# A change to a kernel

A Trainium2 kernel in Tile. Each change is traced through the code before it is run; then its result is given, and at the end why.

## The inputs

From the reference program:

~~~python
D_MODEL = 1024
BATCH = 1
SEQ = 512
DEPTH = 2
MLA_HEADS = 8
MLA_NOPE_DIM = 128
MLA_ROPE_DIM = 64
MLA_V_DIM = 128
MLA_Q_RANK = 384
MLA_KV_RANK = 256
ROPE_THETA = 10000.0
SWA_Q_HEADS = 16
SWA_KV_HEADS = 4
SWA_HEAD_DIM = 64
WINDOW = 128
REL_BUCKETS = 32
REL_MAX_DIST = 128
D_FF = 4 * D_MODEL
BLOCK = 128
LN_EPS = 1e-5
RMS_EPS = 1e-6
kernel_name = 'yoco_mla_swa_sink_t5_deepnorm'
_drawn_inputs = setup_inputs
def setup_inputs(seed: int = 0) -> dict:
    key = jax.random.key(seed)
    ks = jax.random.split(key, 20)
    n_a = DEPTH // 2
    n_b = DEPTH - n_a
    beta = (8 * DEPTH) ** -0.25
    f32 = jnp.float32
    def nrm(k, shape, fan_in, gain=1.0):
        return jax.random.normal(k, shape, f32) * (gain * fan_in ** -0.5)
    in_w = MLA_Q_RANK + MLA_KV_RANK + MLA_ROPE_DIM
    kv_k = nrm(ks[8], (D_MODEL, 1, SWA_KV_HEADS * SWA_HEAD_DIM), D_MODEL)
    kv_v = nrm(ks[9], (D_MODEL, 1, SWA_KV_HEADS * SWA_HEAD_DIM), D_MODEL, beta)
    return {
        'x': jax.random.normal(ks[0], (BATCH, SEQ, D_MODEL), f32),
        'mla_w_in': nrm(ks[1], (n_a, D_MODEL, in_w), D_MODEL),
        'mla_g_q': 1.0 + 0.05 * jax.random.normal(ks[2], (n_a, MLA_Q_RANK), f32),
        'mla_g_kv': 1.0 + 0.05 * jax.random.normal(ks[3], (n_a, MLA_KV_RANK), f32),
        'mla_w_uq': nrm(ks[4], (n_a, MLA_Q_RANK, MLA_HEADS, MLA_NOPE_DIM + MLA_ROPE_DIM), MLA_Q_RANK),
        'mla_w_uk': nrm(ks[5], (n_a, MLA_KV_RANK, MLA_HEADS, MLA_NOPE_DIM), MLA_KV_RANK),
        'mla_w_uv': nrm(ks[6], (n_a, MLA_KV_RANK, MLA_HEADS, MLA_V_DIM), MLA_KV_RANK, beta),
        'mla_w_o': nrm(ks[7], (n_a, MLA_HEADS * MLA_V_DIM, D_MODEL), MLA_HEADS * MLA_V_DIM, beta),
        'kv_w_shared': jnp.concatenate([kv_k, kv_v], axis=1).reshape(D_MODEL, 2 * SWA_KV_HEADS * SWA_HEAD_DIM),
        'swa_w_q': nrm(ks[10], (n_b, D_MODEL, SWA_Q_HEADS * SWA_HEAD_DIM), D_MODEL),
        'swa_sinks': 0.5 * jax.random.normal(ks[11], (n_b, SWA_Q_HEADS), f32),
        'swa_w_o': nrm(ks[12], (n_b, SWA_Q_HEADS * SWA_HEAD_DIM, D_MODEL), SWA_Q_HEADS * SWA_HEAD_DIM, beta),
        'rel_bias': 0.5 * jax.random.normal(ks[13], (REL_BUCKETS, SWA_Q_HEADS), f32),
        'mlp_w_up': nrm(ks[14], (DEPTH, D_MODEL, D_FF), D_MODEL),
        'mlp_w_down': nrm(ks[15], (DEPTH, D_FF, D_MODEL), D_FF, beta),
        'ln_mix_g': 1.0 + 0.05 * jax.random.normal(ks[16], (DEPTH, D_MODEL), f32),
        'ln_mix_b': 0.02 * jax.random.normal(ks[17], (DEPTH, D_MODEL), f32),
        'ln_mlp_g': 1.0 + 0.05 * jax.random.normal(ks[18], (DEPTH, D_MODEL), f32),
        'ln_mlp_b': 0.02 * jax.random.normal(ks[19], (DEPTH, D_MODEL), f32),
    }
def setup_inputs(seed=0):
    import zlib
    import numpy as np
    out = dict(_drawn_inputs(seed))
    spreads = {}
    factors = {'mla_g_q': 8.0, 'mla_g_kv': 8.0, 'mla_w_uk': 2.722, 'swa_sinks': 22.926, 'rel_bias': 4.223}
    for name, (base, spread) in spreads.items():
        noise = np.random.default_rng([zlib.crc32(name.encode()), seed]).standard_normal(out[name].shape)
        drawn = base * np.exp(spread * noise) if base else spread * noise
        out[name] = __import__('jax').numpy.asarray(drawn.astype(out[name].dtype))
    for name, factor in factors.items():
        out[name] = (out[name] * factor).astype(out[name].dtype)
    return out
~~~

## The kernel

This version passes the check below. Parts that the changes do not touch are left out, as marked.

~~~python
import math
from contextlib import ExitStack
import numpy as np
import concourse.bass as bass
from concourse import mybir
F32 = mybir.dt.float32
F32R = mybir.dt.float32r
AF = mybir.ActivationFunctionType
ALU = mybir.AluOpType
PSUM = bass.MemoryType.PSUM
DRAM = bass.MemoryType.DRAM
P = 128
D = 1024
S = 512
NT = S // P
KD = D // P
QR, KVR = 384, 256
H = 8
NOPE, ROPE = 128, 64
FF = 4096
NFF = 4
SQH, SKVH, SHD = 16, 4, 64
GRP = SQH // SKVH
ALPHA = math.sqrt(2.0)
MLA_SCALE = (NOPE + ROPE) ** -0.5
SWA_SCALE = SHD ** -0.5
NEG = -3.0e38
LN_EPS, RMS_EPS = 1e-5, 1e-6
BANDW = 384
POOL_O, POOL_SO = (0, 2), (0, 1, 2)
# ... lines 31 to 37 stand in the diff
def build(tc, nc, io, out):
    with ExitStack() as top:
        cp = top.enter_context(tc.tile_pool(name="cp", bufs=1))
        wp = top.enter_context(tc.tile_pool(name="wp", bufs=1))
        xp = top.enter_context(tc.tile_pool(name="xp", bufs=1))
        sp = top.enter_context(tc.tile_pool(name="sp", bufs=1))
        ps = top.enter_context(tc.tile_pool(name="ps", bufs=1, space=PSUM))
        dr = top.enter_context(tc.tile_pool(name="dr", bufs=1, space=DRAM))
        n_names = [0]
        lo, hi = slice(0, 64), slice(64, 128)
        def nm(s):
            n_names[0] += 1
            return f"{s}_{n_names[0]}"
        def bank(cols=512, tag="mm", bufs=6):
            return ps.tile([P, cols], F32, tag=tag, bufs=bufs, name=nm(tag), padded_shape=[P, 512])
        def tbank():
            return bank(512, "tr", 2)
        def f32(ap):
            return ap.bitcast(F32)
        def split(dst_h, dst_l, src, engine=None, keep=False):
            high = nc.scalar.activation(dst_h, src, AF.Copy)
            if keep:
                pe(high)
            low = (engine or nc.vector).tensor_sub(dst_l, src, f32(dst_h))
            if pinned[0] and engine in (None, nc.vector):
                pe(low)
            return high, low
        def behind(pair):
            both = ExitStack()
            for ins in pair or ():
# ... lines 68 to 71 left out
        pinned = [False]
        def pin(ins):
            if pinned[0]:
                pe(ins)
        def group(dst, pairs, first=True, last=True, **kw):
            for i, (st, mv) in enumerate(pairs):
                pe(nc.tensor.matmul(
                    dst, st, mv, start=first and i == 0, stop=last and i == len(pairs) - 1, **kw
                ))
        def three(sh, sl, mh, ml):
            return [(sh, mh), (sh, ml), (sl, mh)]
        stream, off_ring = [], []
        fetchers, at_hand, fetched = {}, {}, set()
        def tiles_of_weights(aside=None):
            if aside:
                return aside()
            wh = wp.tile([P, 1024], F32R, tag="wh", bufs=4, name=nm("wh"))
            wl = wp.tile([P, 1024], F32R, tag="wl", bufs=4, name=nm("wl"))
            return wh, wl
        def raw_tile():
            return wp.tile([P, 1024], F32, tag="raw", bufs=2, name=nm("raw"))
        def queue(name, ap, low=nc.vector):
            index = len(stream)
            def make(pieces=1, between=None):
                cols = ap.shape[-1]
                raw = at_hand.pop(index) if index in at_hand else raw_tile()
                wh, wl = tiles_of_weights()
                for j in range(pieces):
                    c = slice(j * cols // pieces, (j + 1) * cols // pieces)
                    if between:
                        between(j)
                    if index not in fetched:
                        pe(nc.sync.dma_start(raw[:, c], ap[:, c]))
                    split(wh[:, c], wl[:, c], raw[:, c], low)
                return wh, wl
            def fetch(raw):
                at_hand[index] = raw
                fetched.add(index)
                pe(nc.sync.dma_start(raw[:, : ap.shape[-1]], ap))
            fetchers[index] = fetch
            stream.append((name, make))
            off_ring.append(False)
        def aside_of(i):
            mp = mlp_pool[0]
            if i == 3:
                return [mp.tile([P, 1024], F32R, tag=tag, bufs=1, name=nm("w_" + tag)) for tag in ("a11", "a21")]
            tag, bufs = (("fac", 3), ("quada", 1), ("quadb", 1))[i]
# ... lines 119 to 125 stand in the diff
                    if (key, a) == ("U", "a"):
                        quads[a] = xp.tile([P, 4, 512], F32, tag="xt", bufs=8, name=nm("wq"))
                    elif (key, a) == ("U", "b"):
                        quads[a] = xtok.tile([P, 4, 512], F32, tag="gb", bufs=1, name=nm("wq"))
                    else:
                        quads[a] = mlp_pool[0].tile([P, 4, 512], F32, tag="quad" + a, bufs=1, name=nm("wq"))
                return quads[a][:, 2 * jp : 2 * jp + 2, :]
            def flat(ap):
# ... lines 134 to 141 stand in the diff
            def loaded(a, jp, at, *more, aside=None):
                pe(nc.sync.dma_start(half(a, jp), chunk(*at, jp)))
                return grown(a, jp, *more, aside=aside)
            def alone(jp, aside=None):
                raw = raw_tile()
                pe(nc.sync.dma_start(raw.rearrange("p (a b) -> p a b", a=2), chunk(1, 0, jp)))
                wh, wl = tiles_of_weights(aside)
                split(wh, wl, raw)
                return wh, wl
            of = {
# ... lines 152 to 158 stand in the diff
            }
            def add(n, asides=(None, None)):
                for jp, aside in enumerate(asides):
                    make = (lambda jp=jp, aside=aside: of[n](jp, aside)) if aside else (lambda jp=jp: of[n](jp))
                    stream.append((name, make))
                    off_ring.append(aside is not None)
            return add
        def steps_of():
            rows = [(-1, FIRST_STEPS)] + [(q, STEPS) for q in range(NFF - 2)] + [(NFF - 2, LAST_STEPS)]
            for q, row in rows:
                for x in row.split():
                    yield x[0], q + ("'" in x), int(x[-1])
        for kp in range(4):
            queue("w_kv", io["w_kv"][kp])
        for kp in range(4):
            queue("w_q", io["w_q"][kp])
        queue("w_uv", io["w_uv"][0])
        queue("w_h", io["w_h"][0])
        queue("w_qr", io["w_qr"][0], nc.gpsimd)
        queue("w_qr", io["w_qr"][1][:, 0:512], nc.gpsimd)
        for h in range(1, H):
            if h == 4:
                queue("w_uv", io["w_uv"][1])
            queue("w_h", io["w_h"][h], nc.gpsimd)
        for c in range(8):
            queue("w_o", io["w_o"][c], nc.gpsimd if c in POOL_O else nc.vector)
        holds = []
        def mlp_stream(l):
            holds.append(len(stream) + 1)
            def up(q):
                return lambda r, c, jp: io["up"][
                    l, q * 8 + 4 * c + 2 * jp : q * 8 + 4 * c + 2 * jp + 2, :, r * 512 : (r + 1) * 512
                ].rearrange("c p x -> p c x")
            def down(q):
                return lambda r, c, jp: io["down"][l, q * 8 + 4 * c + 2 * (1 - r) + jp].rearrange(
# ... lines 194 to 207 stand in the diff
        first_sq = len(stream)
        for m in range(8):
            queue("w_sq", io["w_sq"][m], nc.gpsimd if m else nc.vector)
            if m == 0:
                for half_ in range(2):
                    queue("w_v", io["w_v"][half_])
        for c in range(8):
            queue("w_so", io["w_so"][c], nc.gpsimd if c in POOL_SO else nc.vector)
        mlp_stream(1)
        ready = {}
        state = {"next": 0, "at": 0, "hold": 0}
        AHEAD = 4
        def prep(i, *pieces):
            name, make = stream[i]
            ready[i] = (name, *make(*pieces))
        def prepare(n):
            state["hold"] += n
            while state["next"] < state["hold"]:
                prep(state["next"])
                state["next"] += 1
        def weights(name):
            i = state["at"]
            state["at"] += 1
            while state["next"] < len(stream):
                on_ring = len([j for j in range(i, state["next"] + 1) if not off_ring[j]])
                if on_ring > AHEAD or state["next"] >= state["hold"] or (off_ring[state["next"]] and mlp_pool[0] is None):
                    break
                prep(state["next"])
                state["next"] += 1
            got, wh, wl = ready.pop(i)
            assert got == name
            return wh, wl
        def xt_pair():
            hs = [xp.tile([P, 4, S], F32R, tag="xt", bufs=8, name=nm("xth")) for _ in range(2)]
            ls = [xp.tile([P, 4, S], F32R, tag="xt", bufs=8, name=nm("xtl")) for _ in range(2)]
            return hs, ls
        class Feat:
            def __init__(self):
                self.hs, self.ls = xt_pair()
            def h(self, k, cols=slice(0, S)):
                return self.hs[k // 4][:, k % 4, cols]
            def l(self, k, cols=slice(0, S)):
                return self.ls[k // 4][:, k % 4, cols]
            def turn(self, t):
                turn_tokens(t, self)
        zeros = cp.tile([P, P + 512], F32R, name="zeros")
        nc.gpsimd.memset(f32(zeros), 0.0)
        b = bank()
        group(b, [(zeros[:, :P], zeros[:, P:])] * WARM)
        x0 = Feat()
        xraw = [xp.tile([P, 4, S], F32, tag="xt", bufs=8, name=nm("xraw")) for _ in range(2)]
        def load_x(k, n):
            at = k // 4, slice(k % 4, k % 4 + n)
            src = xraw[at[0]][:, at[1], :]
            pe(nc.sync.dma_start(src, io["xT"][:, k : k + n, :]))
            split(x0.hs[at[0]][:, at[1], :], x0.ls[at[0]][:, at[1], :], src)
        state["hold"] = len(stream)
        prep(0, 2, lambda j: load_x(j, 1))
        spare = [xp.tile([P, 2, 1024], F32, tag="xt", bufs=8, name=nm("spare")) for _ in range(2)]
# ... lines 267 to 273 left out
        state["next"] = 4
        ident = cp.tile([P, P], F32, name="ident")
        pe(nc.sync.dma_start(ident, io["ident"]))
        gq = cp.tile([P, 3], F32, name="gq")
        pe(nc.sync.dma_start(gq, io["g_q"]))
        gkv = cp.tile([P, 2], F32, name="gkv")
        pe(nc.sync.dma_start(gkv, io["g_kv"]))
        sink = cp.tile([P, SQH], F32, name="sink")
        pe(nc.sync.dma_start(sink, io["sinks"].partition_broadcast(P)))
        relb = cp.tile([33, SQH], F32, name="relb")
        nc.gpsimd.memset(relb[32:33, :], 1.0)
        small = nc.sync.dma_start(relb[0:32, :], io["rel"])
        pe(small)
        half = cp.tile([P, 1], F32, name="half")
        nc.gpsimd.memset(half, -0.5)
        sink8 = cp.tile([P, SQH], F32, name="sink8")
        nc.vector.tensor_scalar(sink8, sink, 8.0, None, ALU.mult)
        def rsqrt_of(v):
            r = sp.tile([P, 1], F32, tag="rs", bufs=8, name=nm("rs"))
            nc.gpsimd.tensor_tensor(r, v, half, ALU.pow)
            return r
        xs = [None] * NT
        def load_gb(g, b):
            gb = xtok.tile([P, 2, D], F32, tag="gb", bufs=1, name=nm("gb"))
            pe(nc.sync.dma_start(gb[:, 0, :], g.partition_broadcast(P)))
            pe(nc.sync.dma_start(gb[:, 1, :], b.partition_broadcast(P)))
            return gb
        def layer_norm(t, gb, dst):
            x = xs[t]
            mv = sp.tile([P, 2], F32, tag="mv", bufs=4, name=nm("mv"))
            pin(nc.vector.bn_aggr(mv, stats[t]))
            stats[t] = None
            v = sp.tile([P, 1], F32, tag="v", bufs=8, name=nm("v"))
            pin(nc.vector.tensor_scalar(v, mv[:, 1:2], LN_EPS, None, ALU.add))
            r = rsqrt_of(v)
            pin(nc.vector.scalar_tensor_tensor(x, x, mv[:, 0:1], gb[:, 0, :], ALU.subtract, ALU.mult))
            n = 2 if dst is None and t == NT - 1 else 1
            for i in range(n):
                c = slice(i * D // n, (i + 1) * D // n)
                pin(nc.vector.scalar_tensor_tensor(x[:, c], x[:, c], r, gb[:, 1, c], ALU.mult, ALU.add))
                if dst is None:
                    nc.sync.dma_start(out[t * P : (t + 1) * P, c], x[:, c])
        def turn_tokens(t, dst):
            tk = slice(t * P, (t + 1) * P)
            for n in range(2):
                pt = tbank().rearrange("p (a b) -> p a b", a=4)
                for a in range(4):
                    k = n * 4 + a
                    pe(nc.tensor.transpose(pt[:, a, :], xs[t][:, k * P : (k + 1) * P], ident))
# ... lines 323 to 326 left out
            def h(self, k, cols):
                return self.hs[k // 4][:, k % 4, cols]
            def l(self, k, cols):
                return self.ls[k // 4][:, k % 4, cols]
        class TokMajor:
# ... lines 332 to 334 left out
            def group(self, b, t, kp, w, cols=slice(0, 512)):
                tk = slice(t * P, (t + 1) * P)
                wh, wl = w
                for kk in range(2):
                    k, c = 2 * kp + kk, slice(kk * 512 + cols.start, kk * 512 + cols.stop)
                    group(b, three(self.src.h(k, tk), self.src.l(k, tk), wh[:, c], wl[:, c]), k == 0, k == 7)
# ... lines 341 to 349 left out
            def finish(self, gb=None, dst=None, early=None):
                for kp in range(4):
                    for t in range(NT):
                        if (t, kp) not in self.done:
                            self.part(t, kp)
                if gb is not None:
                    gb = gb()
                    ws = [weights(self.name) for _ in range(4)]
                    for t in range(NT):
                        n = 2 if dst is None and t == NT - 1 else 1
                        for i in range(n):
                            c = slice(i * 512 // n, (i + 1) * 512 // n)
                            b = bank(512 // n)
                            for kp in range(4):
                                self.group(b, t, kp, ws[kp], c)
                            pinned[0] = early
                            with tc.high_priority():
                                self.evac(t, slice(512 + c.start, 512 + c.stop), b)
                            pinned[0] = False
                        pinned[0] = early
                        with tc.high_priority():
                            layer_norm(t, gb, dst)
                        if early:
                            prepare(early[t])
                        pinned[0] = False
                        if dst is not None and t in (1, 2):
                            with tc.high_priority():
                                dst.turn(t - 1)
                else:
                    bs = [bank() for _ in range(NT)]
                    for kp in range(4):
                        w = weights(self.name)
                        for t in range(NT):
                            self.group(bs[t], t, kp, w)
                    for t in range(NT):
                        self.evac(t, slice(512, D), bs[t])
# ... lines 386 to 409 left out
        def count(t, c):
            n = 256 if t == NT - 1 else 512
            if stats[t] is None:
                stats[t] = sp.tile([P, D // n, 6], F32, tag="bn", bufs=4, name=nm("bn"), padded_shape=[P, 4, 6])
            for i in range(c.start // n, c.stop // n):
                pin(nc.vector.bn_stats(stats[t][:, i, :], xs[t][:, i * n : (i + 1) * n]))
        def add_scaled(t, c, b):
            pin(nc.vector.scalar_tensor_tensor(xs[t][:, c], xs[t][:, c], ALPHA, b, ALU.mult, ALU.add))
        def add_plain(t, c, b):
            nc.vector.tensor_add(xs[t][:, c], b, xs[t][:, c])
# ... lines 420 to 422 left out
        def add_last(t, c, b):
            add_plain(t, c, b)
            count(t, c)
        def feat_major(src, w, dst, cols=slice(0, S), ks=range(KD)):
            wh, wl = w
# ... lines 428 to 430 left out
        def begin(src, chunks):
            state["hold"] = len(stream)
            ws = [weights(name) for name, _ in chunks]
            for half_ in range(2):
                cols = slice(half_ * 256, half_ * 256 + 256)
                for i, (_, evac) in enumerate(chunks):
                    b = bank(256)
                    early = half_ == 0 and i == len(chunks) - 1
# ... lines 439 to 447 left out
        class Factors:
# ... lines 449 to 452 left out
            def sum(self, n, a11, a12, a21, a22):
                if n == 5:
                    self.a = self.scratch()
                    nc.vector.tensor_sub(self.a, a21, a22)
                    return self.a
                if n == 3:
                    nc.vector.tensor_sub(self.a, self.a, a11)
                    self.b = self.scratch()
                    nc.vector.tensor_add(self.b, a12, self.a)
                    return self.b
                if n == 7:
                    nc.vector.tensor_sub(self.b, a11, a21)
                    return self.b
                return {1: a11, 2: a12, 4: a22, 6: self.a if n == 6 else None}[n]
        class XFactors(Factors):
# ... lines 468 to 471 left out
            def part(self, n, p):
                at = {1: (0, 0), 2: (0, 1), 5: (1, 0), 3: (1, 1), 6: (2, 0), 7: (2, 1), 4: (3, p)}[n]
                tile = (at[0], p if n != 4 else 0)
                if tile not in self.tiles:
                    self.tiles[tile] = xp.tile([P, 2, 4, 256], F32R, tag="xt", bufs=8, name=nm(("xth", "xtl")[p]))
                return self.tiles[tile][:, at[1]]
            def turn(self, t):
                half_, tk = t // 2, slice(t % 2 * P, (t % 2 + 1) * P)
                if t % 2 == 0:
                    self.xf[half_] = self.mp.tile([P, 2, 4, 256], F32R, tag="fac", bufs=3, name=nm("xf"))
                pts = []
                for n in range(2):
                    pt = tbank().rearrange("p (a b) -> p a b", a=4)
                    pts.append(pt)
                    for a in range(4):
                        k = n * 4 + a
                        pe(nc.tensor.transpose(pt[:, a, :], xs[t][:, k * P : (k + 1) * P], ident))
                    if half_ == 0:
                        split(self.part(n + 1, 0)[:, :, tk], self.part(n + 1, 1)[:, :, tk], pt)
                    nc.scalar.activation(f32(self.xf[half_][:, n, :, tk]), pt, AF.Copy)
                if half_ == 1:
                    if t % 2 == 0:
                        self.a = self.scratch()
                    nc.vector.tensor_sub(self.a[:, :, tk], pts[0], f32(self.xf[1][:, 1, :, tk]))
                    split(self.part(5, 0)[:, :, tk], self.part(5, 1)[:, :, tk], self.a[:, :, tk], keep=True)
                if t == NT - 1:
                    state["hold"] = len(stream)
                    quarters = [f32(self.xf[i][:, n]) for i in range(2) for n in range(2)]
                    first = split(self.part(3, 0), self.part(3, 1), self.sum(3, *quarters))
                    with behind(first):
                        for n in (6, 7, 4):
                            split(self.part(n, 0), self.part(n, 1), self.sum(n, *quarters))
                    state["first"] = first
        def mlp(src, gb, dst, mp):
            u2 = [mp.tile([P, 512], F32, name=nm("u2")) for _ in range(2)]
            lows, highs = slice(0, 512), slice(512, D)
            own_bank = {1: 1, 2: 1, 5: 5, 7: 7, 4: 7, 6: 6}
            def take(t, c, b):
                nc.vector.tensor_sub(xs[t][:, c], xs[t][:, c], b)
            class Block:
                def __init__(self, q):
# ... lines 513 to 515 left out
                    self.down = Factors(mp)
                    self.fac = {}
                def bank(self, key, i):
                    if (key, i) not in self.banks:
                        self.banks[key, i] = tbank() if key == ("U", 6) else bank()
                    return self.banks[key, i]
# ... lines 522 to 525 left out
                def up(self, n):
                    w = [weights("up") for _ in range(2)]
                    key = {3: 3}.get(n) or own_bank[n]
                    for j in range(4):
                        b = self.bank(("U", key), j // 2)
                        wh, wl = w[j // 2]
                        for k in range(4):
                            c = slice(j % 2 * 512 + k * P, j % 2 * 512 + (k + 1) * P)
                            group(
                                b[:, j % 2 * 256 : j % 2 * 256 + 256],
                                three(wh[:, c], wl[:, c], src.part(n, 0)[:, k, :], src.part(n, 1)[:, k, :]),
                                n not in (2, 4) and k == 0 and j % 2 == 0, k == 3, skip_group_check=True,
# ... lines 538 to 540 left out
                        if (self.q, j) == (0, 1) and n in (1, 2):
                            with tc.high_priority():
                                src.turn(n + 1)
                def up_out(self, n, i):
                    pairs = slice(2 * i, 2 * i + 2)
                    of = lambda key: self.banks[("U", key), i].rearrange("p (a b) -> p a b", a=2)
                    done = None
                    if n == 1:
                        if i == 0:
                            self.u = self.down.scratch()
                        nc.scalar.activation(self.u[:, pairs], of(1), AF.Copy)
                    elif n == 2:
                        nc.scalar.activation(self.quarter("a12")[:, pairs], of(1), AF.Relu)
                        if i == 1:
                            nc.scalar.activation(self.g["a12"], self.g["a12"], AF.Square)
                    elif n == 6:
                        if i == 0:
                            self.v = self.down.scratch()
                        nc.vector.tensor_add(self.u[:, pairs], of(6), self.u[:, pairs])
                        nc.vector.tensor_sub(self.v[:, pairs], of(5), self.u[:, pairs])
                        done = "a11"
                        nc.vector.tensor_add(self.quarter(done)[:, pairs], of(3), self.v[:, pairs])
                    elif n == 7:
                        done = "a21"
                        nc.vector.tensor_sub(self.quarter(done)[:, pairs], self.v[:, pairs], of(7))
                    elif n == 4:
                        done = "a22"
                        nc.vector.tensor_add(self.quarter(done)[:, pairs], of(7), self.u[:, pairs])
# ... lines 569 to 583 stand in the diff
                    for t in range(2):
                        tk = slice(t * P, (t + 1) * P)
                        b = self.bank(("D", key), t)
                        for m in range(4):
                            wh, wl = w[m // 2]
                            c = slice(m % 2 * 512, (m % 2 + 1) * 512)
                            group(
                                b, three(f[:, 0, m, tk], f[:, 1, m, tk], wh[:, c], wl[:, c]),
                                n not in (2, 3, 4) and m == 0, m == 3, skip_group_check=True,
                            )
                        add = add_scaled if self.q == 0 else add_plain
                        if n == 1 and self.q == 0:
                            nc.vector.tensor_copy(u2[t], b)
                        elif n in (1, 6):
                            nc.vector.tensor_add(u2[t], b, u2[t])
                        elif n == 2:
                            add(t, lows, b)
                        elif n == 5:
                            add(2 + t, highs, b)
                        elif n == 3:
                            add(t, highs, b)
                        elif n == 7:
                            take(2 + t, highs, b)
                        elif n == 4:
                            add(2 + t, lows, b)
            blocks = [Block(q) for q in range(NFF)]
            steps = list(steps_of())
            at = {}
# ... lines 612 to 647 stand in the diff
            const = mp.tile([P, C_ALL], F32, name="const")
            with tc.issue_after(small.ins):
                nc.sync.dma_start(const, io["const"])
            cmask = const[:, C_MASK : C_MASK + 512]
            cos = const[:, C_COS : C_COS + 256].rearrange("p (t d) -> p t d", t=NT)
            sin = const[:, C_SIN : C_SIN + 256].rearrange("p (t d) -> p t d", t=NT)
            ckv_h = mp.tile([P, 2, S], F32R, name="ckv_h")
            ckv_l = mp.tile([P, 2, S], F32R, name="ckv_l")
            khh = mp.tile([P, S], F32R, name="khh")
            kll = mp.tile([P, S], F32R, name="kll")
            cq_h = mp.tile([P, 3, S], F32R, name="cq_h")
            cq_l = mp.tile([P, 3, S], F32R, name="cq_l")
            qrot = mp.tile([P, NT, 512], F32, name="qrot")
            def scratch():
                return mp.tile([P, 512], F32, tag="p", bufs=4, name=nm("p"))
            def normed(b, n):
# ... lines 664 to 667 left out
                nc.vector.tensor_scalar(v, ss, 1.0 / n, RMS_EPS, ALU.mult, ALU.add)
# ... lines 669 to 681 left out
            def rope(dst, src, t, n, other):
                s = src.rearrange("p (h d) -> p h d", h=n)
                d = dst.rearrange("p (h d) -> p h d", h=n)
# ... lines 685 to 690 left out
                nc.vector.tensor_add(dst, dst, other)
# ... lines 692 to 700 left out
            kvb = [bank(320) for _ in range(NT)]
            for kp in range(4):
                wh, wl = weights("w_kv")
                for t in range(NT):
                    tk = slice(t * P, (t + 1) * P)
                    for kk in range(2):
                        k, c = 2 * kp + kk, slice(kk * 320, (kk + 1) * 320)
                        group(kvb[t], three(x0.h(k, tk), x0.l(k, tk), wh[:, c], wl[:, c]), k == 0, k == 7)
            def bias_bands():
                ohot, es = qrot[:, 0, :], qrot[:, 1, :]
                with tc.issue_after(small.ins):
                    nc.sync.dma_start(ohot[:33, :BANDW], io["oh"])
                eb = bank()
# ... lines 714 to 720 left out
            for t in range(NT):
                with tc.high_priority():
                    kvn.append(normed(kvb[t], KVR))
                rot_key(t, kvb[t])
            ws = [weights("w_q") for _ in range(4)]
            qn = []
            qb = [None] * NT
            def query_latent(t, ks):
                tk = slice(t * P, (t + 1) * P)
                for k in ks:
                    wh, wl = ws[k // 2]
                    c = slice(k % 2 * QR, (k % 2 + 1) * QR)
                    group(qb[t], three(x0.h(k, tk), x0.l(k, tk), wh[:, c], wl[:, c]), k == 0, k == 7)
            for t in range(NT):
                if t != 1:
                    qb[t] = bank(QR)
                if t == 0:
                    qb[1] = bank(QR)
# ... lines 739 to 743 left out
                if t == 1:
                    with tc.high_priority():
                        normed_t(kvn, range(2), gkv, ckv_h, ckv_l)
                if t == 2:
                    with tc.high_priority():
                        for part, dst in ((0, khh), (1, kll)):
# ... lines 750 to 752 left out
                            nc.scalar.activation(dst, pt, AF.Copy)
                with tc.high_priority():
                    qn.append(normed(qb[t], QR))
            v_h, v_l = [], []
            def values_in():
                v_h.append(xp.tile([P, NT, S], F32R, tag="xt", bufs=8, name=nm("vh")))
                v_l.append(xp.tile([P, NT, S], F32R, tag="xt", bufs=8, name=nm("vl")))
            def values(w, t):
                wh, wl = w
                tk = slice(t * P, (t + 1) * P)
# ... lines 763 to 778 left out
            def head_queries(h):
                wh, wl = heads[h]["w"]
# ... lines 781 to 806 left out
            for t in range(NT):
                tk = slice(t * P, (t + 1) * P)
                b = bank()
                for r in range(3):
                    wh, wl = ws[r // 2]
# ... lines 812 to 815 left out
            oh = [xp.tile([P, 4, S], F32R, tag="xt", bufs=8, name=nm("oh")) for _ in range(2)]
            ol = [xp.tile([P, 4, S], F32R, tag="xt", bufs=8, name=nm("ol")) for _ in range(2)]
# ... lines 818 to 846 left out
            def turn(h, i):
                a = heads[h]
                if i == 0:
                    a["pt"] = [
                        mp.tile([P, NT, S], F32R, tag=f"pt{part}", bufs=2, name=nm("pt")) for part in range(2)
                    ]
                p = a["p", i]
                pt = tbank()
                for kb in range(i + 1):
                    pe(nc.tensor.transpose(pt[:, kb * P : (kb + 1) * P], p[:, kb * P : (kb + 1) * P], ident))
                c = slice(i * P, (i + 1) * P)
                pth, ptl = a["pt"]
                split(
                    pth[:, : i + 1, c], ptl[:, : i + 1, c], pt[:, : (i + 1) * P].rearrange("p (a b) -> p a b", b=P)
                )
# ... lines 862 to 896 left out
        xtok = top.enter_context(tc.tile_pool(name="xtok", bufs=1))
        for t in range(NT):
            xs[t] = xtok.tile([P, D], F32, tag="x", bufs=NT, name=nm("x"))
            pe(nc.sync.dma_start(xs[t], io["x"][t * P : (t + 1) * P, :]))
        gb = lambda: load_gb(io["ln_mix_g"][0], io["ln_mix_b"][0])
        x2 = Feat()
        with tc.tile_pool(name="mlp0", bufs=1) as mp:
# ... lines 904 to 909 left out
        with tc.tile_pool(name="swa", bufs=1) as mp:
# ... lines 911 to 920 left out
            def values(t):
                if t == 0:
                    wv.extend(weights("w_v") for _ in range(2))
                tk = slice(t * P, (t + 1) * P)
                b = bank(256)
                for k in range(KD):
                    wh, wl = wv[k // 4]
# ... lines 928 to 930 left out
            oh = [xp.tile([P, 4, S], F32R, tag="xt", bufs=8, name=nm("oh")) for _ in range(2)]
            ol = [xp.tile([P, 4, S], F32R, tag="xt", bufs=8, name=nm("ol")) for _ in range(2)]
# ... lines 933 to 996 left out
            def turn(h, _):
                p = ps_of[h]
                pth = mp.tile([P, NT, 256], F32R, tag="pth", bufs=2, name=nm("pth"))
                ptl = mp.tile([P, NT, 256], F32R, tag="ptl", bufs=2, name=nm("ptl"))
                for k2 in range(2):
                    pt = tbank().rearrange("p (a b) -> p a b", a=2)
                    for a in range(2):
                        kb = 2 * k2 + a
                        pe(nc.tensor.transpose(pt[:, a, 0:P], p[:, kb, P:256], ident))
                        if kb + 1 < NT:
                            pe(nc.tensor.transpose(pt[:, a, P:256], p[:, kb + 1, 0:P], ident))
                    if k2 == 0:
                        split(pth[:, 0:2, :], ptl[:, 0:2, :], pt)
                    else:
                        flat = lambda z: z.rearrange("p a b -> p (a b)")
                        c = slice(512, 512 + 384)
                        split(flat(pth)[:, c], flat(ptl)[:, c], flat(pt)[:, 0:384])
                pts[h] = pth, ptl
            ob = [None] * 8
            def mix(h):
# ... lines 1017 to 1029 left out
                low = mp.tile([64, S], F32, tag="low", bufs=2, name=nm("low"))
# ... lines 1031 to 1054 left out
        gb = lambda: load_gb(io["ln_mix_g"][1], io["ln_mix_b"][1])
        with tc.tile_pool(name="mlp1", bufs=1) as mp:
# ... lines 1057 to 1061 left out
def _const_block():
# ... lines 1063 to 1065 left out
    half = ROPE // 2
# ... lines 1067 to 1097 left out
def kernel(**inputs):
# ... lines 1099 to 1112 left out
    up, down = a["mlp_w_up"], a["mlp_w_down"]
# ... lines 1114 to 1146 left out
    arrays, io = {}, {}
    for name, v in host.items():
        v = np.ascontiguousarray(v)
        arrays[f"in_{name}"] = v
        io[name] = nc.dram_tensor(f"in_{name}", v.shape, F32, kind="ExternalInput").ap()
# ... lines 1152 to 1156 left out
~~~

## The check

Each version is built for the chip and then run in the instruction-level simulator with its race detector on. The run must end, and the outputs must be finite and agree with the reference within bounds. A version can fail by a data race, a semaphore race, a deadlock, NaN or inf, wrong values, a read of memory that it has not written, or a refusal by the build. The simulator fills memory that was never written with NaN and refuses most reads of bytes that still belong to an earlier tile. Tile gives a tile its slot at its first write; tiles of one tag take their slots in the order in which the code first writes them, while other ready work may be reordered; a deadlock over slots is found when the kernel is built.

## Change 1, to the kernel above

~~~diff
--- before.py
+++ after.py
@@ -31,7 +31,7 @@
 WARM = 10
 ON_POOL = ("w_h", "w_o", "w_sq", "w_so")
 STEPS = "U'1 D5 U'2 D3 U'5 D6 D7 U'3 D4 U'6 U'7 U'4 D'1 D'2"
-FIRST_STEPS, LAST_STEPS = "U'1 U'2 U'5 U'3 U'6 U'7 U'4 D'1 D'2", "U'1 D5 U'2 D3 U'5 D6 D7 U'3 U'6 U'7 U'4 D4"
+FIRST_STEPS, LAST_STEPS = "U'1 U'2 U'5 U'3 U'6 U'7 U'4 D'1 D'2", STEPS + " D'5 D'3 D'6 D'7 D'4"
 AHEAD_S, AHEAD_B = 3, 2
 C_MASK, C_COS, C_SIN = 0, 512, 768
 C_ALL = 1024
@@ -119,7 +119,7 @@
             pair = mp.tile([P, 2, 1024], F32R, tag=tag, bufs=bufs, name=nm("w_" + tag))
             return pair[:, 0], pair[:, 1]
         mlp_pool = [None]
-        def queue_seven(name, key, chunk):
+        def queue_seven(name, key, chunk, last=False):
             quads = {}
             def half(a, jp):
                 if a not in quads:
@@ -134,8 +134,9 @@
                 return ap.rearrange("p a b -> p (a b)")
             def grown(a, jp, *more, aside=None):
                 wh, wl = tiles_of_weights(aside)
+                low = nc.gpsimd if last and jp else nc.vector
                 with behind(state.pop("first", None) if (key, a, jp) == ("U", "b", 1) else None):
-                    split(wh, wl, flat(half(a, jp)), keep=(a, bool(more)) == ("b", True) and key == "U")
+                    split(wh, wl, flat(half(a, jp)), low, keep=(a, bool(more)) == ("b", True) and key == "U")
                 if more:
                     nc.gpsimd.dma_start(half(a, jp), chunk(*more, jp), accum_op=ALU.add)
                 return wh, wl
@@ -152,7 +153,7 @@
                 1: lambda jp, aside=None: loaded("a", jp, (0, 0), 0, 1, aside=aside),
                 5: lambda jp: grown("a", jp, 1, 1),
                 6: lambda jp: grown("a", jp, 1, 0),
-                4: lambda jp: grown("a", jp),
+                4: lambda jp, aside=None: grown("a", jp, aside=aside),
                 2: alone,
                 3: lambda jp: loaded("b", jp, (1, 1), 0, 1),
                 7: lambda jp: grown("b", jp),
@@ -194,14 +195,17 @@
                     "p (a b) -> p a b", a=2
                 )
             add = {("U", q): queue_seven("up", "U", up(q)) for q in range(NFF)}
-            add |= {("D", q): queue_seven("down", "D", down(q)) for q in range(NFF - 1)}
+            add |= {("D", q): queue_seven("down", "D", down(q), q == NFF - 1) for q in range(NFF)}
+            def spare_pair():
+                pair = xp.tile([P, 2, 1024], F32R, tag="xt", bufs=8, name=nm("w_xt"))
+                return pair[:, 0], pair[:, 1]
             for i, (which, q, n) in enumerate(steps_of()):
                 if i < 2:
                     add[which, q](n, [lambda j=2 * i + jp: aside_of(j) for jp in range(2)])
+                elif (which, q, n) == ("D", NFF - 1, 4):
+                    add[which, q](n, [spare_pair] * 2)
                 else:
                     add[which, q](n)
-            for c in range(8):
-                queue("down", io["down"][l, (NFF - 1) * 8 + c])
         mlp_stream(0)
         for m in range(2):
             queue("w_k", io["w_k"][m])
@@ -569,15 +573,66 @@
                     if done and i == 1:
                         nc.scalar.activation(self.g[done], self.g[done], AF.Relu)
                         nc.scalar.activation(self.g[done], self.g[done], AF.Square)
-                def factor(self, n, quad=False):
-                    if quad:
-                        f = mp.tile([P, 2, 4, 256], F32R, tag="quada", bufs=1, name=nm("fac"))
-                    else:
-                        f = mp.tile([P, 2, 4, 256], F32R, tag="fac", bufs=3, name=nm("fac"))
+                def factor(self, n):
+                    f = mp.tile([P, 2, 4, 256], F32R, tag="fac", bufs=3, name=nm("fac"))
                     g = [self.g.get(a) for a in ("a11", "a12", "a21", "a22")]
-                    split(f[:, 0], f[:, 1], g[2] if n == 0 else self.down.sum(n, *g))
+                    split(f[:, 0], f[:, 1], self.down.sum(n, *g))
                     self.fac[n] = f
+                def products(self, n, f, w, t, b, cols=slice(0, 512), first=True):
+                    tk = slice(t * P, (t + 1) * P)
+                    for m in range(4):
+                        wh, wl = w[m // 2]
+                        c = slice(m % 2 * 512 + cols.start, m % 2 * 512 + cols.stop)
+                        group(
+                            b, three(f[:, 0, m, tk], f[:, 1, m, tk], wh[:, c], wl[:, c]),
+                            first and m == 0, m == 3, skip_group_check=True,
+                        )
+                def down_last(self, n):
+                    if n == 7:
+                        for t in range(2):
+                            self.last_pair(t)
+                        return
+                    w = [weights("down") for _ in range(2)]
+                    f = self.fac.pop(n)
+                    key = {3: 5}.get(n) or own_bank[n]
+                    for t in range(2):
+                        b = self.bank(("D", key), t)
+                        self.products(n, f, w, t, b, first=n not in (2, 3))
+                        if n == 1:
+                            nc.vector.tensor_add(u2[t], b, u2[t])
+                            nc.gpsimd.tensor_sub(xs[2 + t][:, highs], xs[2 + t][:, highs], u2[t])
+                            nc.gpsimd.tensor_sub(xs[t][:, highs], xs[t][:, highs], u2[t])
+                            nc.gpsimd.tensor_add(xs[2 + t][:, lows], xs[2 + t][:, lows], u2[t])
+                        elif n == 2:
+                            add_last(t, lows, b)
+                        elif n == 5:
+                            add_plain(2 + t, highs, b)
+                        elif n == 3:
+                            add_plain(t, highs, b)
+                        elif n == 6:
+                            whole(t, lambda: (take(t, highs, b), count(t, highs)))
+                            take(2 + t, highs, b)
+                            add_plain(2 + t, lows, b)
+                def last_pair(self, t):
+                    if t == 0:
+                        self.w74 = [[weights("down") for _ in range(2)] for _ in range(2)]
+                    b = bank()
+                    self.products(7, self.fac[7], self.w74[0], t, b)
+                    take(2 + t, highs, b)
+                    count(2 + t, highs)
+                    add_plain(2 + t, lows, b)
+                    n = 2 if dst is None and t == 1 else 1
+                    for i in range(n):
+                        c = slice(i * 512 // n, (i + 1) * 512 // n)
+                        b = bank(512 // n)
+                        self.products(4, self.fac[4], self.w74[1], t, b, c)
+                        if i < n - 1:
+                            add_last(2 + t, c, b)
+                    whole(2 + t, lambda: add_last(2 + t, c, b))
                 def down_(self, n):
+                    if self.q == NFF - 1:
+                        self.down_last(n)
+                        return
                     w = [weights("down") for _ in range(2)]
                     f = self.fac.pop(n)
                     key = {3: 5}.get(n) or own_bank[n]
@@ -612,36 +667,31 @@
             for i, (which, q, n) in enumerate(steps):
                 if which == "D":
                     i_q = steps.index(("U", q, {1: 6, 2: 2}.get(n, 4)))
-                    i_last = steps.index(("U", q + 1, {2: 2, 3: 2}.get(n, 6))) - 1
+                    i_last = len(steps) if q == NFF - 1 else steps.index(("U", q + 1, {2: 2, 3: 2}.get(n, 6))) - 1
                     at.setdefault(max(min(i - 2, i_last), i_q), []).append((q, n))
+            gbs = []
+            def whole(t, evac):
+                if not gbs:
+                    gbs.append(gb())
+                pinned[0] = dst is not None
+                with tc.high_priority():
+                    evac()
+                    layer_norm(t, gbs[0], dst)
+                if dst is not None and t == NT - 1:
+                    prepare(1)
+                pinned[0] = False
+                if dst is not None and t in (1, 2):
+                    with tc.high_priority():
+                        dst.turn(t - 1)
             for i, (which, q, n) in enumerate(steps):
+                if (which, q, n) == ("D", NFF - 1, 7) and dst is not None:
+                    state["hold"] = first_sq
                 if which == "U":
                     blocks[q].up(n)
-                else:
+                elif (q, n) != (NFF - 1, 4):
                     blocks[q].down_(n)
-                    if (q, n) == (NFF - 2, 6):
-                        for t in range(2):
-                            take(t, highs, u2[t])
-                            take(2 + t, highs, u2[t])
-                            add_plain(2 + t, lows, u2[t])
                 for q_, n_ in sorted(at.get(i, ()), key=lambda x: [y[2] for y in steps if y[0] == "D" and y[1] == x[0]].index(x[1])):
                     blocks[q_].factor(n_)
-            b = blocks[NFF - 1]
-            b.factor(2)
-            b.factor(1)
-            b.factor(4)
-            b.factor(0, True)
-            class Hidden:
-                def h(self, k, cols):
-                    return self.of(0, k, cols)
-                def l(self, k, cols):
-                    return self.of(1, k, cols)
-                def of(self, p, k, cols):
-                    n = ((2, 1), (4, 0))[cols.start // 256][k // 4]
-                    return b.fac[n][:, p, k % 4, cols.start % 256 : cols.start % 256 + P]
-            if dst is not None:
-                state["hold"] = first_sq
-            TokMajor(Hidden(), add_last, "down").finish(gb, dst, dst and (0, 0, 0, 1))
         ed = dr.tile([SQH, BANDW], F32, name="ed")
         band = dr.tile([SQH, P, 256], F32, name="band")
         with tc.tile_pool(name="mla", bufs=1) as mp:
~~~

### Trace

1. Hunks in order.
   - `LAST_STEPS` becomes `STEPS` plus `D'5 D'3 D'6 D'7 D'4`.
   - `queue_seven` gets `last`.
   - `grown` may put its low subtraction on gpsimd.
   - Product 4 accepts an `aside`.
   - A seventh-product queue is made for the down weights of q=3; its product 4 uses `spare_pair`, tag "xt". The eight plain `queue("down", ...)` entries go.
   - `factor` loses `quad`. `products`, `down_last` and `last_pair` are new.
   - The factor schedule gets a new `i_last`. `whole` replaces `TokMajor.finish`. The `u2` fold at (NFF-2,6) goes.

2. Step order. Number the last row: U'1=0, D5=1, U'2=2, D3=3, U'5=4, D6=5, D7=6, U'3=7, D4=8, U'6=9, U'7=10, U'4=11, D'1=12, D'2=13, D'5=14, D'3=15, D'6=16, D'7=17, D'4=18. With q=2, `q + ("'" in x)` gives 3 for primed steps. `STEPS` is assigned on the line before `LAST_STEPS`, so the concatenation is legal.

3. Are the factors there in time, within three "fac" slots? `max(min(i - 2, i_last), i_q)` gives factor 1 at 10 (U6 is 9), 2 at 11, 5 at 12 (U4 is 11), 3 at 13, 6 at 14, 7 at 15, 4 at 16. A factor is made after its step, so D'1 has consumed f1 before f5 is written, D'2 has consumed f2 before f3, and so on. After step 16 only f7 and f4 live. `last_pair` at step 17 reads `self.fac[7]` and `self.fac[4]`, both made. `sum` runs as 5, 3, 6, 7, 4: a=a21-a22, a-=a11, b=a12+a, then a, then b=a11-a21, then a22. No scratch is read after being replaced.

4. Does the algebra match blocks 0 to 2?
   - Blocks 0 to 2 collect P1 and P6 in `u2`. The deleted fold applied it once; now `n == 1` adds the last P1 and applies `u2`: minus to both highs, plus to `xs[2 + t]` lows.
   - The last P6 is applied straight from its bank with the same signs.
   - P7 goes minus to `(2 + t, highs)` and plus to `(2 + t, lows)`, then P4 to the lows. The old path put P7+P4 in one bank, the same sum.
   - P2 accumulates on P1's bank and P3 on P5's through `first=n not in (2, 3)`; `last_pair` starts all its fresh banks with `first=True`.
   
   D2's last additions to `u2` (step 5) precede step 12, and all `add_scaled` calls belong to q=0.

5. Weight layout for q=3. The removed loop read `io["down"][l, 24 + c]`, chunks 0-3 for lows with `k // 4` = 0 mapped to fac 2 (a12) and 1 to fac 1 (a11). `down(3)` reads `24 + 4 * c + 2 * (1 - r) + jp`: r=1, paired with a12 in product 2, gives chunks 0,1; r=0 gives 2,3. Column half is c. The old and new indexings agree, so the host packing, left out, needs no change.

6. Are the statistics taken on final values? For t=0,1 the lows are counted after P2, their last addition. The highs get P5+P3, minus `u2`, then P6 inside `whole`, then `count`. For rows 2,3 the highs are counted after P7 and the lows by `add_last` after P4. For t=3, `count` uses n=256: c=0:256 gives i=0, 256:512 gives 1, highs give 2 and 3. With dst not None, c=0:512 gives 0 and 1. Each slot of the stats tile is written once. The lambdas are called at once, so `c`, `b` and `t` hold the right values.

7. The weight ring. Name the last 14 entries: D1=0,1; D2=2,3; D5=4,5; D3=6,7; D6=8,9; D7=10,11; D4=12,13 (off ring); then w_k=14,15 and w_sq from 16.
   - At i=8 the ring holds 8-11, so 12 and 13 are prepared. At i=9, 14 is prepared, waiting for the slot of 8, whose readers need nothing from 14.
   - At step 17 the hold becomes `first_sq`=16. i=10 prepares 15.
   - At i=11, would 16 take the slot of 10, still read for t=1? `state["next"] >= state["hold"]` stops it. `prepare(1)` comes in `whole(3)`, after the last products are traced.
   
   The counts close at four `wh` slots.

8. Do the "xt" slots cycle? `XFactors` has seven tiles: (0,0), (0,1), (1,0), (1,1), (2,0), (2,1), (3,0). The U quad a makes eight. The two spare pairs are first written at i=8, after every U'3 product is traced, so their slots come free without needing them. x2's four tiles are first written by `dst.turn(0)` in `whole(1)`, later in code. Six new tiles in eight slots, each 4*512*4 = 2*1024*4 = 8192 bytes. No cycle appears.

9. "gb" and the quads. "gb" has one slot, shared with the U quad b. `gb()` is first called in D'6, after U'7, the last reader of b. The D quads a and b of q=3 are loaded by products 1 and 3, after D4 and D7 of q=2 in the stream. In layer 1 the same sequence runs with dst None, and the stream ends at entry 13.

10. Engine legality. The gpsimd additions to `xs` read `u2` and `xs`, both SBUF; `wl` and the quads are SBUF as well. The Trainium skill's PSUM page says GpSimd cannot touch PSUM, and no new gpsimd operand is there. Vector instructions with a bank take just one PSUM input.

11. Could a cross-engine race open on `xs`? Vector and gpsimd now both write it. The accesses are on tiles, so Tile supplies the waits between engines. `grown` with `more` queues its accumulating DMA after a gpsimd subtraction reading the same half; that is again a tracked tile dependency.

12. PSUM. "mm" has six banks, "tr" two. D'1/D'2 hold two, D'5/D'3 two, D'6 two, and `last_pair` takes fresh ones, freed after evacuation. In the accumulation P1 then P2, no other matmul starts in that bank: the D banks are own tiles of a whole bank. By the skill's PSUM page a VectorE read leaves the written bits, so P2 adds as intended.

13. Names. `whole`, `gbs`, `add_last`, `count` and `u2` are closures bound before the first call; a bare `bank()` in `Block` methods resolves to the outer function. `self.w74` is set at t=0.

14. Weighing. The riskiest new access is the spare "xt" pair together with w_k prepared beside D7's weights. The hold at `first_sq` and the trace position after U'3 close it. No fault was found in values, slots or legality; the ordering helper `pe` is left out, and a slot cycle through it remains the main residual risk. The forecast is a pass.

Verdict before the run: it passes the check (chance of passing: 83 in 100).

### Result

The version passed the check. It also gave the right result on a Trainium2 chip.

## Why change 1 passed

A near version deadlocked:

~~~text
DeadlockException: Deadlock detected!
Tile wh_834_5044 (needed by I-5047, InstActivation from kernel.py::58) is waiting for a slot of tag 'wh' of pool 'wp' (bufs=4); all of that tag's slots are held by wh_815_4961, wh_818_4995, wh_823_5006, wh_831_5038.
Tile raw_839_5055 (needed by I-5058, InstDMACopy from kernel.py::104) is waiting for a slot of tag 'raw' of pool 'wp' (bufs=2); all of that tag's slots are held by raw_833_5043, raw_836_5049.
If the tiles on a line above must be live at the same time, raise bufs= for their tag or give some of them another tag.
  line 1204, in kernel: with _tile.TileContext(nc, schedule_with_timeline_sim=True) as tc:
~~~

From that version to this one:

~~~diff
--- before.py
+++ after.py
@@ -670,15 +670,14 @@
                     i_last = len(steps) if q == NFF - 1 else steps.index(("U", q + 1, {2: 2, 3: 2}.get(n, 6))) - 1
                     at.setdefault(max(min(i - 2, i_last), i_q), []).append((q, n))
-            early = dst and (0, 0, 0, 1)
             gbs = []
             def whole(t, evac):
                 if not gbs:
                     gbs.append(gb())
-                pinned[0] = early
+                pinned[0] = dst is not None
                 with tc.high_priority():
                     evac()
                     layer_norm(t, gbs[0], dst)
-                if early:
-                    prepare(early[t])
+                if dst is not None and t == NT - 1:
+                    prepare(1)
                 pinned[0] = False
                 if dst is not None and t in (1, 2):
~~~

The sharp place is the tail of layer 0, where `whole` runs inside the stream of weights. `whole(0)` and `whole(1)` belong to D'6; `state["hold"] = first_sq` is set only before D'7. Until then the hold is `len(stream)`, set in `XFactors.turn`. The passing lines call `prepare(1)` only at `t == NT - 1`, after the hold was lowered and the last products are traced, so it takes one entry, the first `w_sq`.

The near version had `if early: prepare(early[t])`. At t=0 that is `prepare(0)`. It adds nothing to the hold, but `while state["next"] < state["hold"]` still runs, to `len(stream)`, in D'6.

The message fits: raw_833/wh_834, raw_836 and raw_839 are spaced by three names, as back-to-back `prep` calls number them (raw, wh, wl). wh_834 finds four "wh" slots held, raw_839 finds two "raw" slots held. The full cycle is likely, not shown: `pe` is left out.

The kernel before the change made the same `early` calls safely, because the hold was set before `finish`. The deciding rules come from the code (`prepare`'s loop) and from the message (bufs=4, bufs=2).

The trace in hindsight. The forecast was right. Step 7 decided it: the hold at `first_sq` stops entry 16 at i=11, and `prepare(1)` "comes in `whole(3)`". Recounted, 12 and 13 are prepared at i=8, 14 at i=9, 15 at i=10. It did not say that `whole(0)` runs in D'6 before that hold, which is where the near version broke. The result settles the doubt in step 14 about a slot cycle through `pe`, which rested on left-out lines, and the host packing left out in step 5.

To carry over. When a prefetch call moves to an earlier point in a kernel, check what the limit it runs to holds at that point: an increment of zero still drains the loop up to a limit that has not been lowered yet.
